# A change to a kernel

A Trainium2 kernel in Tile. Each change is traced through the code before it is run; then its result is given, and at the end why.

## The inputs

From the reference program:

~~~python
D_MODEL = 1024
BATCH = 1
SEQ = 256
DEPTH = 2
N_HEADS = 16
N_KV_HEADS = 4
HEAD_DIM = D_MODEL // N_HEADS
GROUP = N_HEADS // N_KV_HEADS
QKV_DIM = (N_HEADS + 2 * N_KV_HEADS) * HEAD_DIM
ROT_DIM = HEAD_DIM // 4
ROPE_THETA = 500000.0
MOBA_BLOCK = 256
MOBA_TOPK = 3
MOBA_QCHUNK = 16
SWA_WINDOW = 128
D_FF = 3584
N_EXPERTS = 8
TOP_K = 2
PLE_DIM = 256
LN_EPS = 1e-5
N_EVEN = (DEPTH + 1) // 2
N_ODD = DEPTH // 2
kernel_name = "moba_swa_sink_deepnorm_moe_hybrid"
_drawn_inputs = setup_inputs
def setup_inputs(seed: int = 0) -> dict:
    key = jax.random.key(seed)
    ks = jax.random.split(key, 20)
    f32 = jnp.float32
    beta = (8.0 * DEPTH) ** -0.25
    def nrm(k, shape, fan_in, scale=1.0):
        return jax.random.normal(k, shape, f32) * (scale * fan_in ** -0.5)
    x = jax.random.normal(ks[0], (BATCH, SEQ, D_MODEL), f32)
    p = jax.random.normal(ks[1], (DEPTH, BATCH, SEQ, PLE_DIM), f32)
    positions = jnp.broadcast_to(jnp.arange(SEQ, dtype=jnp.int32)[None, :], (BATCH, SEQ))
    w_qkv = nrm(ks[2], (DEPTH, D_MODEL, QKV_DIM), D_MODEL)
    w_o = nrm(ks[3], (DEPTH, N_HEADS * HEAD_DIM, D_MODEL), N_HEADS * HEAD_DIM, beta)
    ln_mix_g = 1.0 + 0.05 * jax.random.normal(ks[4], (DEPTH, D_MODEL), f32)
    ln_mix_b = 0.02 * jax.random.normal(ks[5], (DEPTH, D_MODEL), f32)
    ln_ffn_g = 1.0 + 0.05 * jax.random.normal(ks[6], (DEPTH, D_MODEL), f32)
    ln_ffn_b = 0.02 * jax.random.normal(ks[7], (DEPTH, D_MODEL), f32)
    sinks = 0.5 * jax.random.normal(ks[8], (N_ODD, N_HEADS), f32)
    w_ffn_gate = nrm(ks[9], (N_EVEN, D_MODEL, D_FF), D_MODEL)
    w_ffn_up = nrm(ks[10], (N_EVEN, D_MODEL, D_FF), D_MODEL)
    w_ffn_down = nrm(ks[11], (N_EVEN, D_FF, D_MODEL), D_FF, beta)
    w_router = nrm(ks[12], (N_ODD, D_MODEL, N_EXPERTS), D_MODEL)
    w_exp_gate = nrm(ks[13], (N_ODD, N_EXPERTS, D_MODEL, D_FF), D_MODEL)
    w_exp_up = nrm(ks[14], (N_ODD, N_EXPERTS, D_MODEL, D_FF), D_MODEL)
    w_exp_down = nrm(ks[15], (N_ODD, N_EXPERTS, D_FF, D_MODEL), D_FF, beta)
    w_ple_proj = nrm(ks[16], (DEPTH, PLE_DIM, D_MODEL), PLE_DIM, 0.5)
    w_ple_gate = nrm(ks[17], (DEPTH, D_MODEL, D_MODEL), D_MODEL)
    return {"x": x, "p": p, "positions": positions, "w_qkv": w_qkv, "w_o": w_o,
            "ln_mix_g": ln_mix_g, "ln_mix_b": ln_mix_b, "ln_ffn_g": ln_ffn_g, "ln_ffn_b": ln_ffn_b,
            "sinks": sinks, "w_ffn_gate": w_ffn_gate, "w_ffn_up": w_ffn_up, "w_ffn_down": w_ffn_down,
            "w_router": w_router, "w_exp_gate": w_exp_gate, "w_exp_up": w_exp_up, "w_exp_down": w_exp_down,
            "w_ple_proj": w_ple_proj, "w_ple_gate": w_ple_gate}
def setup_inputs(seed=0):
    import zlib
    import numpy as np
    out = dict(_drawn_inputs(seed))
    spreads = {}
    factors = {'sinks': 8.0}
    for name, (base, spread) in spreads.items():
        noise = np.random.default_rng([zlib.crc32(name.encode()), seed]).standard_normal(out[name].shape)
        drawn = base * np.exp(spread * noise) if base else spread * noise
        out[name] = __import__('jax').numpy.asarray(drawn.astype(out[name].dtype))
    for name, factor in factors.items():
        out[name] = (out[name] * factor).astype(out[name].dtype)
    return out
~~~

## The kernel

This version passes the check below. Parts that the changes do not touch are left out, as marked.

~~~python
import math
from contextlib import ExitStack, contextmanager
import numpy as np
import concourse.bass as bass
import concourse.tile as tile
from concourse import mybir
from concourse._compat import with_exitstack
from concourse.masks import make_identity
F32 = mybir.dt.float32
F32R = mybir.dt.float32r
BF16 = mybir.dt.bfloat16
I32 = mybir.dt.int32
# ... lines 13 to 17 left out
P = 128
D = 1024
S = 256
NT = S // P
KD = D // P
NH, NKV, DH = 16, 4, 64
NQ = NH * DH
NK = NKV * DH
QKV = NQ + 2 * NK
# ... lines 27 to 29 left out
DFF = 3584
NE = 8
PLE = 256
DEPTH = 2
EPS = 1e-5
ALPHA = (2.0 * DEPTH) ** 0.25
NEG = -1e30
# ... lines 37 to 67 stand in the diff
    const = ctx.enter_context(tc.tile_pool(name="const", bufs=1))
    act = ctx.enter_context(tc.tile_pool(name="act", bufs=1))
    wraw = ctx.enter_context(tc.tile_pool(name="wraw", bufs=1))
    whl = ctx.enter_context(tc.tile_pool(name="whl", bufs=1))
    ps = ctx.enter_context(tc.tile_pool(name="ps", bufs=1, space=PSUM))
    def acc_bank(name):
        return ps.tile([P, CB], F32, tag="acc", bufs=4, name=name)
    def gu_bank(name):
        return ps.tile([P, CB], F32, tag="gu", bufs=2, name=name)
    def tr_bank(name):
        return ps.tile([P, CB], F32, tag="tr", bufs=2, name=name)
# ... lines 79 to 113 stand in the diff
        pool, tag, size = ring_slot("hl")
        hi = pool.tile([P, 2048], F32R, tag=tag + "hi", bufs=size, name=f"hi_{name}")
        lo = pool.tile([P, 2048], F32R, tag=tag + "lo", bufs=size, name=f"lo_{name}")
        n = nk * cols
        pieces = [slice(i * piece, (i + 1) * piece) for i in range(n // piece)]
# ... lines 119 to 137 stand in the diff
        nc.tensor.matmul(o, xl, wh, start=False, stop=stop)
    def split_psum(hi, lo, src):
        nc.scalar.activation(hi, src, AF.Copy)
        nc.vector.tensor_tensor(lo, src, hi.bitcast(F32), op=ALU.subtract)
    @contextmanager
    def in_order(engines=("PE", "DVE", "Activation", "Pool")):
# ... lines 144 to 146 left out
        for e in engines:
            last = None
            for ins in traced[start:]:
                if ins.engine == getattr(mybir.EngineType, e):
                    if last is not None:
                        tc.add_manual_dep(ins, last.name, mybir.DependencyInfo(
# ... lines 153 to 155 left out
    for t in range(NT):
        x.append(act.tile([P, D], F32, tag=f"x{t}", name=f"x_in{t}"))
# ... lines 158 to 186 left out
    def rope_tables():
# ... lines 188 to 208 left out
        src = ang
        for n, cc in ((kh, c1), (kl, c1), (kh, c2), (kl, c2), (kk, c3)):
            nc.vector.scalar_tensor_tensor(r, n, -cc, src, op0=ALU.mult, op1=ALU.add)
            src = r
# ... lines 213 to 215 left out
        nc.vector.tensor_scalar(sinn[:, :, 0, :], sinn[:, :, 1, :], -1.0, None, op0=ALU.mult)
        nc.vector.tensor_scalar(kk, r, -1.0, None, op0=ALU.mult)
        nc.vector.tensor_tensor(kk, kk, r, op=ALU.max)
        nc.vector.tensor_scalar(kk, kk, -1.0, math.pi / 2, op0=ALU.mult, op1=ALU.add)
        nc.scalar.activation(cosd[:, :, 0, :], kk, AF.Sin)
        nc.vector.tensor_copy(cosd[:, :, 1, :], cosd[:, :, 0, :])
    def transposed(xt, t, name, bank=None):
        hi, lo = x_parts(t, name)
        for h in range(2):
            transpose_half(xt, hi, lo, h, (bank or tr_bank)(f"pt_{name}{t}{h}"))
        return hi, lo
    def x_parts(t, name):
        return [act.tile([P, KD, P], F32R, tag=f"xT{s}", bufs=2, name=f"xT{s}_{name}{t}") for s in "hl"]
    def transpose_half(xt, hi, lo, h, pt):
        for k in range(4):
            nc.tensor.transpose(pt[:, k * P:(k + 1) * P], xt[:, (4 * h + k) * P:(4 * h + k + 1) * P], ident)
# ... lines 232 to 242 stand in the diff
    def ln_stats(st, z, c):
        nc.vector.bn_stats(st[:, c, :], z[:, c * CB:(c + 1) * CB])
    def ln_scale(st, mv):
        nc.vector.bn_aggr(mv[:, 0:2], st.rearrange("p a b -> p (a b)"))
        nc.vector.tensor_scalar(mv[:, 2:3], mv[:, 1:2], EPS, None, op0=ALU.add)
        nc.gpsimd.tensor_tensor(mv[:, 3:4], mv[:, 2:3], mhalf, op=ALU.pow)
    def ln_center(z, xo, mv, lg, cs):
        nc.vector.scalar_tensor_tensor(xo[:, cs], z[:, cs], mv[:, 0:1], lg[:, cs], op0=ALU.subtract, op1=ALU.mult)
    def ln_shift(xo, mv, lb, cs):
        nc.vector.scalar_tensor_tensor(xo[:, cs], xo[:, cs], mv[:, 3:4], lb[:, cs], op0=ALU.mult, op1=ALU.add)
    halves = [slice(c * CB, (c + 1) * CB) for c in range(2)]
    def layer_norm(z, lg, lb, xo, t):
        st, mv = ln_tiles(t)
        for c in range(2):
            ln_stats(st, z, c)
        ln_scale(st, mv)
        for cs in halves:
            ln_center(z, xo, mv, lg, cs)
            ln_shift(xo, mv, lb, cs)
    def new_x(t, name):
        return act.tile([P, D], F32, tag=f"x{t}", name=f"{name}{t}")
    def ple_operands(i):
# ... lines 265 to 267 left out
        for t in range(NT):
            pt = tr_bank(f"plt{i}{t}")
# ... lines 270 to 273 left out
    def ple_proj(i, pT, unit):
        wh, wl = unit
        pj = {}
        for t in range(NT):
            for c in range(2):
                b = acc_bank(f"pj{i}{t}{c}")
                for k in range(2):
                    cs = slice(c * CB, (c + 1) * CB)
# ... lines 282 to 286 left out
    def mixer(i, x, xT, rest=None):
        odd = i % 2 == 1
        with tc.tile_pool(name=f"mix{i}", bufs=1, reuse_waits="tile") as mp:
            wq, wo = a["w_qkv"], a["w_o"]
            kT = []
            for h in range(2):
                b = xring.tile([P, 2, 2, 2, S], F32R, tag="xraw", bufs=2, name=f"kT{h}")
                kT.append((b[:, 0], b[:, 1]))
            kzb = xring.tile([P, 2048], F32, tag="xhi", bufs=1, name="kz")
# ... lines 296 to 298 left out
            qTb = xring.tile([P, NT, 2, 4, P], F32R, tag="xlo", bufs=1, name="qT")
            v = mp.tile([P, NT, NK], F32, name="v")
            for t in range(NT):
                nc.gpsimd.memset(kz[t], 0.0)
            if odd:
                sk = mp.tile([P, NH], F32, name="sk")
# ... lines 305 to 311 stand in the diff
                    wh, wl = us[k // 4]
                    mm3(b, xT[t][0][:, k, :], xT[t][1][:, k, :], wh[:, k % 4, :], wl[:, k % 4, :],
                        k == 0, k == KD - 1)
                return b
            def rope(xv, nh, t, name):
                tmp = rtmp[:, t]
                r = xv[:, :, 0:ROT].rearrange("p h (a d) -> p h a d", a=2)
                for s in range(2):
                    nc.vector.tensor_tensor(
                        tmp[:, :nh, s, :], r[:, :, 1 - s, :],
                        sinn[:, t, None, s, :].to_broadcast([P, nh, HALF]), op=ALU.mult)
                for s in range(2):
                    nc.vector.tensor_tensor(
                        r[:, :, s, :], r[:, :, s, :],
                        cosd[:, t, None, s, :].to_broadcast([P, nh, HALF]), op=ALU.mult)
                nc.vector.tensor_tensor(r, r, tmp[:, :nh], op=ALU.add)
            def keys(t, kv):
                nc.vector.tensor_copy(kz[t][:, :, DH:2 * DH], kv[:, 0:NK].rearrange("p (g d) -> p g d", g=NKV))
                nc.scalar.activation(v[:, t, :], kv[:, NK:2 * NK], AF.Copy)
                rope(kz[t][:, :, DH:2 * DH], NKV, t, "k")
            def key_parts(h):
                kTh, kTl = kT[h]
                for t in range(NT):
                    pt = tr_bank(f"kt{i}{h}{t}")
                    for gg in range(2):
                        for b in range(2):
                            c0 = DH if b == 0 else 0
                            nc.tensor.transpose(pt[:, (2 * gg + b) * P:(2 * gg + b + 1) * P],
                                                kz[t][:, 2 * h + gg, c0:c0 + P], ident)
# ... lines 341 to 349 stand in the diff
                rope(q, 8, t, "q")
                qTh, qTl = qTb[:, t, 0], qTb[:, t, 1]
                pt = tr_bank(f"qt{i}{h}{t}")
                for pr in range(4):
                    nc.tensor.transpose(pt[:, pr * P:(pr + 1) * P],
                                        q[:, 2 * pr:2 * pr + 2, :].rearrange("p h d -> p (h d)"), ident)
                split_psum(qTh, qTl, pt.rearrange("p (k t) -> p k t", k=4))
                qT[h, t] = qTh, qTl
            def scores(h, t, bank, pool):
                nkey = (t + 1) * P
                hb = CB // nkey
                qTh, qTl = qT[h, t]
                kTh, kTl = kT[h]
                sb = pool(f"s{i}{h}{t}{bank}")
                mask = m_own if t == 0 else m_two[i].rearrange("p a k -> p (a k)")
                npair = hb // 2
                for pp in range(npair):
                    pr = bank * npair + pp
                    g = pr // 2
                    o = sb[:, pp * 2 * nkey:(pp + 1) * 2 * nkey].rearrange("p (b k) -> p b k", b=2)
                    nc.tensor.matmul(o, qTh[:, pr, :], kTh[:, g, :, 0:nkey], start=pp == 0, stop=False)
                    nc.tensor.matmul(o, qTh[:, pr, :], kTl[:, g, :, 0:nkey], start=False, stop=False)
                    nc.tensor.matmul(o, qTl[:, pr, :], kTh[:, g, :, 0:nkey], start=False, stop=False)
                nc.tensor.matmul(sb, identb, mask[:, None, :].to_broadcast([P, hb, nkey]), start=False, stop=True)
                h0 = h * 8 + bank * hb
                s3 = sb.rearrange("p (h k) -> p h k", h=hb)
                sm = mp.tile([P, 3, 4], F32, tag="sm", bufs=4, name="sm")
                nm, su, rs = sm[:, 0, :hb], sm[:, 1, :hb], sm[:, 2, :hb]
                nc.vector.tensor_reduce(nm, s3, axis=AX.X, op=ALU.max, negate=True)
                if odd:
                    es = mp.tile([P, 4], F32, tag="es", bufs=4, name="es")
# ... lines 381 to 387 stand in the diff
                if odd:
                    nc.vector.tensor_tensor(su, su, es[:, :hb], op=ALU.add)
                nc.vector.reciprocal(rs, su)
                for hh in range(hb):
                    nc.vector.tensor_scalar(pm[:, hh * nkey:(hh + 1) * nkey], pm[:, hh * nkey:(hh + 1) * nkey],
                                            rs[:, hh:hh + 1], None, op0=ALU.mult)
                pt = tr_bank(f"pt{i}{h}{t}{bank}")
# ... lines 395 to 405 stand in the diff
                    for kt in range(t + 1):
                        for b in range(2):
                            hl = 2 * pr + b
                            bank, hh = hl // hb, hl % hb
                            g = (h * 8 + hl) // 4
                            nc.tensor.matmul(ob[b * DH:(b + 1) * DH, pr * P:(pr + 1) * P],
                                             v[:, kt, g * DH:(g + 1) * DH], PT[h, t, bank][:, hh * (t + 1) + kt, :],
                                             start=kt == 0, stop=kt == t)
                split_psum(aTs[t][0][:, 4 * h:4 * h + 4, :], aTs[t][1][:, 4 * h:4 * h + 4, :],
                           ob.rearrange("p (k t) -> p k t", k=4))
            def attend(h, t, pools):
                n = 2 * (t + 1)
                for bank in range(n):
                    scores(h, t, bank, pools[bank])
                values(h, t)
            warm = mp.tile([P, 1], F32, name="warm")
            nc.scalar.activation(warm, mhalf, AF.Exp)
            kvu = q_units(2)
            if rest:
                rest()
            q0u = q_units(0)
            for t in range(NT):
# ... lines 428 to 436 stand in the diff
            for t in range(NT):
                queries(0, t, qb[t])
            key_parts(1)
            pT = ple_operands(i)
            attend(0, 0, [acc_bank] * 2)
# ... lines 442 to 445 left out
            pj = ple_proj(i, pT, pp)
            attend(1, 0, [gu_bank] * 2)
            attend(1, 1, [gu_bank, gu_bank, acc_bank, acc_bank])
            xo, xT = [], []
            for t in range(NT):
                ob = [acc_bank(f"ob{i}{t}{c}") for c in range(2)]
                for h in range(2):
                    for c in range(2):
                        wh, wl = us[h, c]
                        for k in range(4):
                            mm3(ob[c], aTs[t][0][:, 4 * h + k, :], aTs[t][1][:, 4 * h + k, :],
                                wh[:, k, :], wl[:, k, :], h == 0 and k == 0, h == 1 and k == 3)
                z = residual(x, ob, t)
                xn = new_x(t, "xm")
                layer_norm(z, lg, lb, xn, t)
                xo.append(xn)
                xT.append(transposed(xn, t, f"b{i}"))
# ... lines 463 to 469 stand in the diff
            us[m] = [w_unit(src, h * 4 * P, 4, DFF, f * CB, CB, f"{m}{name}{f}{h}", piece=piece) for h in range(2)]
        order = [(m, n) for m in "gu" for n in range(len(toks))]
        if by_token:
            order.sort(key=lambda v: v[1])
        sg, hs = {}, {}
        for m, n in order:
            xh, xl = toks[n]
            b = gu_bank(f"{m}{name}{f}{n}")
            for k in range(KD):
                wh, wl = us[m][k // 4]
                mm3(b, xh[:, k, :], xl[:, k, :], wh[:, k % 4, :], wl[:, k % 4, :], k == 0, k == KD - 1)
            if m == "g":
                sg[n] = hb["sg"][(f + n) % 2]
                nc.scalar.activation(sg[n], b, AF.Silu)
            else:
                hs[n] = hb["h"][(f + n) % 2]
                nc.vector.tensor_tensor(hs[n], b, sg[n], op=ALU.mult)
        return hs
    def h_parts(fp, hv, name, bufs=2):
        pt = tr_bank(f"ht{name}")
        for j in range(4):
            nc.tensor.transpose(pt[:, j * P:(j + 1) * P], hv[:, j * P:(j + 1) * P], ident)
        return h_split(fp, pt, bufs)
    def h_split(fp, pt, bufs):
        hh = fp.tile([P, 4, P], F32R, tag="hTh", bufs=bufs, name="hTh")
        hl = fp.tile([P, 4, P], F32R, tag="hTl", bufs=bufs, name="hTl")
        split_psum(hh, hl, pt.rearrange("p (k t) -> p k t", k=4))
        return hh, hl
    def down_units(wd, off, f, name):
        src = dram(wd, off, [[1, 1]])
        return [w_unit(src, f * CB + h * 2 * P, 2, D, 0, D, f"d{name}{f}{h}") for h in range(2)]
    def down(ob, parts, us, f):
        for k in range(4):
            for c in range(2):
                down_step(ob, parts, us, f, k, c)
    def down_step(ob, parts, us, f, k, c, by_col=False):
        hh, hl = parts
        if by_col:
            wh, wl = (v[:, k, :] for v in us[c])
        else:
            wh, wl = (v[:, k % 2, halves[c]] for v in us[k // 2])
        mm3(ob[c], hh[:, k, :], hl[:, k, :], wh, wl, f == 0 and k == 0, f == NFC - 1 and k == 3)
    def residual(x, ob, t):
        z = act.tile([P, D], F32, tag=f"z{t}", name=f"z{t}")
        for c in range(2):
            cs = slice(c * CB, (c + 1) * CB)
            nc.vector.scalar_tensor_tensor(z[:, cs], x[t][:, cs], ALPHA, ob[c], op0=ALU.mult, op1=ALU.add)
        return z
    def dense_ffn(i, x, xT):
        j = i // 2
# ... lines 520 to 526 stand in the diff
            for f in range(NFC):
                hs = gate_up(hb, a["w_ffn_gate"], a["w_ffn_up"], off, f, xT, f"f{i}", f in (0, NFC - 1))
                if prev is not None:
# ... lines 530 to 536 stand in the diff
                down(ob[t], prev[t], us, NFC - 1)
                z = residual(x, ob[t], t)
# ... lines 539 to 545 stand in the diff
    iota8 = const.tile([P, NE], F32, name="iota8")
    nc.gpsimd.iota(iota8, pattern=[[1, NE]], base=0, channel_multiplier=0, allow_small_or_imprecise_dtypes=True)
    before = const.tile([P, P], BF16, name="before")
    nc.gpsimd.memset(before, 1.0)
    nc.gpsimd.affine_select(before, before, pattern=[[1, P]], compare_op=ALU.is_gt, fill=0.0,
# ... lines 551 to 553 left out
    def router_parts(j):
        wr = const.tile([P, KD, NE], F32, name="wr")
        nc.sync.dma_start(wr, a["w_router"][j].rearrange("(k p) e -> p k e", p=P))
        wrh = const.tile([P, KD, NE], F32R, name="wrh")
        wrl = const.tile([P, KD, NE], F32R, name="wrl")
        nc.scalar.activation(wrh, wr, AF.Copy)
        nc.vector.tensor_tensor(wrl, wr, wrh.bitcast(F32), op=ALU.subtract)
        return wrh, wrl
    def route(i, xT, rp, wrh, wrl):
# ... lines 563 to 578 left out
        for t in range(NT):
# ... lines 580 to 592 left out
            oh = rp.tile([P, 2, NE], F32, name=f"oh{t}")
# ... lines 594 to 600 left out
            gates.append(g)
            selb.append(sb)
            pp = tr_bank(f"pp{t}")
            nc.tensor.matmul(pp[:, :NE], before, sb, start=True, stop=t == 0)
            if t == 1:
                nc.tensor.matmul(pp[:, :NE], ones, selb[0], start=False, stop=True)
            p1 = rp.tile([P, NE], F32, name=f"p1{t}")
            nc.vector.scalar_tensor_tensor(p1, pp[:, :NE], 1.0, sb, op0=ALU.add, op1=ALU.mult)
            pos1.append(p1)
        pc = tr_bank("cnt")
        for t in range(NT):
            nc.tensor.matmul(pc[:, :NE], ones, selb[t], start=t == 0, stop=t == NT - 1)
        most = rp.tile([P, 1], F32, name="most")
        nc.vector.tensor_reduce(most, pc[:, :NE], axis=AX.X, op=ALU.max)
        mosti = rp.tile([P, 1], I32, name="mosti")
        nc.vector.tensor_copy(mosti, most)
        return gates, pos1, mosti
    def moe(i, x, xT, router, pj):
# ... lines 619 to 634 stand in the diff
                return b
            def h_buffers():
                got = {}
                for t, n in enumerate(("sg", "h")):
                    b = act.tile([P, 2, CB], F32, tag=f"x{t}", name=n)
                    got[n] = [b[:, 0, :], b[:, 1, :]]
                return got
            gb = [first_gate(0)]
            gates, pos1, most = route(i, xT, rp, *router)
            xs = []
            for t in range(NT):
# ... lines 646 to 656 stand in the diff
            def first_chunk(e0):
                xh, xl, _, pe = e0
                g = acc_bank("sgg")
                for t in range(NT):
                    nc.tensor.matmul(g, pe[t].bitcast(F32), hb["sg"][t], start=t == 0, stop=t == NT - 1)
                nc.scalar.activation(hb["h"][1], g, AF.Copy)
                b = gu_bank("ue00")
                gate_mm(b, (xh, xl), first_u, range(KD))
                nc.vector.tensor_tensor(hb["h"][0], b, hb["h"][1], op=ALU.mult)
                return [hb["h"][0]]
            def gather(fp, e, p1):
                pe = []
                for t in range(NT):
                    q = fp.tile([P, C], F32R, tag=f"pe{t}", bufs=2, name=f"pe{t}")
                    nc.vector.tensor_scalar(q, iota1, p1[t][:, e:e + 1], None, op0=ALU.is_equal)
                    pe.append(q)
                out2 = []
                for s in range(2):
                    g = act.tile([P, KD, P], F32R, tag=("xTh", "xTl")[s], bufs=2, name=f"xe{s}_{e}")
                    for h in range(2):
                        pg = tr_bank(f"pg{e}{s}{h}")
                        for k in range(4):
                            ks = slice((4 * h + k) * P, (4 * h + k + 1) * P)
                            for t in range(NT):
                                nc.tensor.matmul(pg[:, k * C:(k + 1) * C], xs[t][s][:, ks], pe[t],
                                                 start=t == 0, stop=t == NT - 1)
                        dst = g[:, 4 * h:4 * h + 4, :].rearrange("p k t -> p (k t)")
                        if s == 0:
                            nc.scalar.activation(dst, pg, AF.Copy)
                        else:
                            nc.vector.tensor_copy(dst, pg)
                    out2.append(g)
                pt = tr_bank(f"ppt{e}")
                for t in range(NT):
                    nc.tensor.transpose(pt[:, t * P:(t + 1) * P], pe[t].bitcast(F32), ident)
                peT = fp.tile([P, NT, P], F32R, tag="peT", bufs=2, name="peT")
                nc.scalar.activation(peT.rearrange("p a b -> p (a b)"), pt[:, :NT * P], AF.Copy)
                return out2[0], out2[1], peT, pe
            def scatter_parts(fp, ob, c):
                oh = fp.tile([P, CB], F32R, tag="oh", bufs=1, name="oh")
                ol = fp.tile([P, CB], F32R, tag="ol", bufs=1, name="ol")
                split_psum(oh, ol, ob[c])
                return oh, ol
            def scatter_mm(sp, peT, parts, t):
                for n, o in enumerate(parts):
                    nc.tensor.matmul(sp, peT[:, t, :], o, start=n == 0, stop=n == 1)
            def scatter_add(sp, e, peT, parts, c, t):
                scatter_mm(sp, peT, parts, t)
                scatter_sum(sp, e, c, t)
            def scatter_sum(sp, e, c, t):
                nc.vector.scalar_tensor_tensor(y[t][:, halves[c]], sp, gates[t][:, e:e + 1], y[t][:, halves[c]],
                                               op0=ALU.mult, op1=ALU.add)
            def scatter(fp, e, ob, peT):
                for c in range(2):
                    parts = scatter_parts(fp, ob, c)
                    for t in range(NT):
                        scatter_add(tr_bank(f"sp{e}{c}{t}"), e, peT, parts, c, t)
            def experts(fp, p1, name, first=None):
                got = {0: gather(fp, 0, p1)}
                prev = None
                pend = None
                def finish(prev):
                    pe, pf, parts, ob = prev
                    us = down_units(a["w_exp_down"], (j * NE + pe) * D * DFF, pf, f"{name}{pe}")
                    down(ob, parts, us, pf)
                    return (pe, ob) if pf == NFC - 1 else None
                for e in range(NE):
                    xh, xl = got[e][:2]
                    off = (j * NE + e) * D * DFF
                    ob = [acc_bank(f"eo{name}{e}{c}") for c in range(2)]
                    for f in range(NFC):
                        ready = first is not None and e == 0 and f == 0
# ... lines 729 to 736 stand in the diff
                        if prev is not None:
                            pend = finish(prev)
                        parts = h_parts(fp, hs[0], f"{name}{e}{f}")
                        prev = (e, f, parts, ob)
                        if f == 3 and e + 1 < NE:
                            got[e + 1] = gather(fp, e + 1, p1)
                if first is not None:
                    return prev[2], prev[3], got[NE - 1][2]
                pend = finish(prev)
                scatter(fp, pend[0], pend[1], got[pend[0]][2])
            def ending(parts, ob, peT, oparts, xo, sig):
# ... lines 748 to 758 stand in the diff
                    for k in range(4):
                        down_step(ob, parts, us, f, k, 0, True)
                    turn["hl"] = 0
                    us.append(w_split(raws[1]))
                    pg = [w_parts(r, CB) for r in raws[2:5]]
                    o0 = oparts(ob, 0)
                    high, low = [p[1] for p in pg], [p[2] for p in pg]
                    for n in range(4):
                        high[0](n)
                    low[0](0)
                    for k in range(2):
                        down_step(ob, parts, us, f, k, 1, True)
                    scatter_add(sp[0][0], e, peT, o0, 0, 0)
                    scatter_mm(sp[1][0], peT, o0, 1)
                    low[0](1)
                    for k in range(2, 4):
                        down_step(ob, parts, us, f, k, 1, True)
                    o1 = oparts(ob, 1)
                    ln_stats(st0, y[0], 0)
# ... lines 778 to 792 stand in the diff
                        ln_shift(xo[0], mv0, lb, cs)
                    scatter_sum(sp[1][0], e, 0, 1)
                    transpose_half(xo[0], *xh[0], 0, tr_bank("c00"))
                    scatter_sum(sp[1][1], e, 1, 1)
                    transpose_half(xo[0], *xh[0], 1, tr_bank("c01"))
                    turn["hl"] = 1
                    pg.append(w_parts(raws[5], CB))
                    units = [p[0] for p in pg]
                    for n in range(4):
# ... lines 802 to 808 stand in the diff
                    b = [acc_bank(f"pl{c}") for c in range(2)]
                    gate_mm(b[0], xh[0], units[:2], range(KD))
                    s = gate_sigmoid(b[0], sig(0, 0))
                    gate_mm(b[1], xh[0], units[2:], range(5))
                    for cs in halves:
                        ln_center(y[1], xo[1], mv1, lg, cs)
                    for cs in halves:
                        ln_shift(xo[1], mv1, lb, cs)
                    for h in range(2):
                        transpose_half(xo[1], *xh[1], h, gu_bank(f"c1{h}"))
                    gate_mm(b[1], xh[0], units[2:], range(5, KD))
# ... lines 820 to 844 stand in the diff
                        q = fp.tile([P, NE], F32, name=f"pos2{t}")
# ... lines 846 to 853 stand in the diff
    def gate_mm(b, xT, units, ks):
        xh, xl = xT
        for u in range(2):
            steps = [k for k in ks if k // 4 == u]
            wh, wl = units[u]
            for k in steps:
                nc.tensor.matmul(b, xh[:, k, :], wh[:, k % 4, :], start=k == 0, stop=False)
                nc.tensor.matmul(b, xh[:, k, :], wl[:, k % 4, :], start=False, stop=False)
            for k in steps:
                nc.tensor.matmul(b, xl[:, k, :], wh[:, k % 4, :], start=False, stop=k == KD - 1)
# ... lines 864 to 866 left out
    def gate_out(x, t, cs, s, pj, emit):
        nc.vector.tensor_tensor(s, s, pj, op=ALU.mult)
        nc.vector.tensor_tensor(x[t][:, cs], s, x[t][:, cs], op=ALU.add)
        if emit:
            nc.sync.dma_start(out[0, t * P:(t + 1) * P, cs], x[t][:, cs])
    def ple_token(x, t, xT, pj, us, sig, emit):
        for c in range(2):
            s = sig(t, c)
            parts = 2 if emit and (t, c) == (NT - 1, 1) else 1
            n = CB // parts
            for m in range(parts):
                b = acc_bank(f"pg{t}{c}{m}")[:, :n]
                cs = slice(m * n, (m + 1) * n)
# ... lines 880 to 887 left out
    for i in range(DEPTH):
# ... lines 889 to 894 left out
        else:
            x = dense_ffn(i, x, xT)
            us = [w_unit(*b) for b in ple_gate_blocks(i)]
            xT = [transposed(x[t], t, f"c{i}") for t in range(NT)]
            for t in range(NT):
                ple_token(x, t, xT[t], pj, us, lambda t, c: act.tile([P, CB], F32, tag=f"z{t}", name="sig"), False)
# ... lines 901 to 918 left out
~~~

## The check

Each version is built for the chip and then run in the instruction-level simulator with its race detector on. The run must end, and the outputs must be finite and agree with the reference within bounds. A version can fail by a data race, a semaphore race, a deadlock, NaN or inf, wrong values, a read of memory that it has not written, or a refusal by the build. The simulator fills memory that was never written with NaN and refuses most reads of bytes that still belong to an earlier tile. Tile gives a tile its slot at its first write; tiles of one tag take their slots in the order in which the code first writes them, while other ready work may be reordered; a deadlock over slots is found when the kernel is built.

## Change 1, to the kernel above

~~~diff
--- before.py
+++ after.py
@@ -37,31 +37,10 @@
 CB = 512
 NFC = DFF // CB
 C = 128
-RAW, HL = 3, 4
-PIECE = 1024
-Q_PIECE = 512
-WO_PIECE = 1024
-PM = 2
-MOWN = False
-FFN3 = True
-HTB = 2
-KEEP = False
-POOL = False
-OWN_FIRST = False
-LAZY = True
-XLO = "v"
-FP = 512
-SGC = True
-NB = 1
-PRE = "vvv"
-POST = "gvgv"
-LP = 512
-LP2 = 512
-TF = True
-def ENG(nc, e):
-    return {"v": nc.vector, "g": nc.gpsimd}[e]
-ACT_PT = True
-FP2 = 1024
+XHL = False
+Z = True
+L = True
+DLX = False
 @with_exitstack
 def trunk(ctx: ExitStack, tc: tile.TileContext, a: dict, out: bass.AP):
     nc = tc.nc
@@ -79,35 +58,30 @@
     def dram(t, offset, ap):
         return bass.AP(tensor=t.tensor, offset=t.offset + offset, ap=ap)
     xring = ctx.enter_context(tc.tile_pool(name="xring", bufs=1))
-    standing = (wraw, "raw", RAW, whl, "", HL)
-    second = (xring, "xraw", 2, xring, "x", 1)
-    rings = [standing]
-    turn = {"raw": 0, "hl": 0}
+    standing = [(wraw, "raw", 3)], [(whl, "", 4)]
+    second = [(xring, "xraw", 2)], [(xring, "x", 1)]
+    rings = {}
+    turn = {}
+    def use_rings(raw, hl):
+        rings["raw"], rings["hl"] = raw, hl
+        turn["raw"] = turn["hl"] = 0
     def ring_slot(kind):
-        n = turn[kind]
+        k = turn[kind] % sum(z[2] for z in rings[kind])
         turn[kind] += 1
-        sizes = [r[:3] if kind == "raw" else r[3:] for r in rings]
-        if kind == "hl" and OWN_FIRST:
-            sizes.reverse()
-        k = n % sum(z[2] for z in sizes)
-        for z in sizes:
+        for z in rings[kind]:
             if k < z[2]:
                 return z
             k -= z[2]
-    def use_rings(*r):
-        rings[:] = r
-        turn["raw"] = turn["hl"] = 0
-    def keep(ins):
-        return tc.keep_in_program_order(ins) if KEEP else ins
+    use_rings(*standing)
     def w_load(src, row0, nk, width, col0, cols, name, parts=1):
         pool, tag, size = ring_slot("raw")
         raw = pool.tile([P, 2048], F32, tag=tag, bufs=size, name=f"raw_{name}")
         m = nk // parts
         for i in range(parts):
-            keep(nc.sync.dma_start(
+            nc.sync.dma_start(
                 raw[:, i * m * cols:(i + 1) * m * cols].rearrange("p (k c) -> p k c", c=cols),
                 dram(src, (row0 + i * m * P) * width + col0, [[width, P], [P * width, m], [1, cols]]),
-            ))
+            )
         return raw, nk, cols, name
     def w_parts(loaded, piece):
         raw, nk, cols, name = loaded
@@ -119,19 +93,19 @@
         def high(i):
             cs = pieces[i]
             nc.scalar.activation(hi[:, cs], raw[:, cs], AF.Copy)
-        def low(i, on=nc.vector):
+        def low(i):
             cs = pieces[i]
-            on.tensor_tensor(lo[:, cs], raw[:, cs], hi[:, cs].bitcast(F32), op=ALU.subtract)
+            nc.vector.tensor_tensor(lo[:, cs], raw[:, cs], hi[:, cs].bitcast(F32), op=ALU.subtract)
         return (hi[:, :n].rearrange("p (k c) -> p k c", c=cols),
                 lo[:, :n].rearrange("p (k c) -> p k c", c=cols)), high, low
-    def w_split(loaded, piece=PIECE, on=None):
+    def w_split(loaded, piece=1024):
         unit, high, low = w_parts(loaded, piece)
         for i in range(loaded[1] * loaded[2] // piece):
             high(i)
-            low(i, on or nc.vector)
+            low(i)
         return unit
-    def w_unit(*args, parts=1, piece=PIECE, on=None):
-        return w_split(w_load(*args, parts=parts), piece, on)
+    def w_unit(*args, piece=1024):
+        return w_split(w_load(*args), piece)
     def mm3(o, xh, xl, wh, wl, start, stop):
         nc.tensor.matmul(o, xh, wh, start=start, stop=False)
         nc.tensor.matmul(o, xh, wl, start=False, stop=False)
@@ -232,11 +206,10 @@
         v = pt.rearrange("p (k t) -> p k t", k=4)
         split_psum(hi[:, 4 * h:4 * h + 4, :], lo[:, 4 * h:4 * h + 4, :], v)
     def ln_params(g, b, i):
-        lg = act.tile([P, D], F32, tag="lng", name="lng")
-        lb = act.tile([P, D], F32, tag="lnb", name="lnb")
-        nc.sync.dma_start(lg, dram(g, i * D, [[0, P], [1, D]]))
-        nc.sync.dma_start(lb, dram(b, i * D, [[0, P], [1, D]]))
-        return lg, lb
+        ln = act.tile([P, 2, D], F32, tag="ln", name="ln")
+        for m, v in enumerate((g, b)):
+            nc.sync.dma_start(ln[:, m], dram(v, i * D, [[0, P], [1, D]]))
+        return ln[:, 0], ln[:, 1]
     def ln_tiles(t):
         return (act.tile([P, 2, nc.vector.BN_STATS_DIM], F32, tag=f"st{t}", name="st"),
                 act.tile([P, 4], F32, tag=f"mv{t}", name="mv"))
@@ -305,7 +278,7 @@
                 nc.sync.dma_start(sk, dram(a["sinks"], (i // 2) * NH, [[0, P], [1, NH]]))
             def q_units(j):
                 src = dram(wq, i * D * QKV, [[1, 1]])
-                return [w_unit(src, h * 4 * P, 4, QKV, j * CB, CB, f"qkv{i}{j}{h}", piece=Q_PIECE) for h in range(2)]
+                return [w_unit(src, h * 4 * P, 4, QKV, j * CB, CB, f"qkv{i}{j}{h}", piece=512) for h in range(2)]
             def project(j, us, t):
                 b = gu_bank(f"qkv{i}{j}{t}")
                 for k in range(KD):
@@ -341,9 +314,6 @@
                     split_psum(kTh[:, :, :, t * P:(t + 1) * P], kTl[:, :, :, t * P:(t + 1) * P],
                                pt.rearrange("p (g b t) -> p g b t", g=2, b=2))
             aTs, qT, PT = {}, {}, {}
-            if not LAZY:
-                for t in range(NT):
-                    aTs[t] = [mp.tile([P, KD, P], F32R, name=f"aT{s}{t}") for s in "hl"]
             def queries(h, t, bank):
                 q = mp.tile([P, 8, DH], F32, tag="q", bufs=2, name="q")
                 nc.scalar.activation(q.rearrange("p h d -> p (h d)"), bank, AF.Copy, scale=DH ** -0.5)
@@ -381,7 +351,7 @@
                     nc.vector.scalar_tensor_tensor(nm, sk[:, h0:h0 + hb], -1.0, nm, op0=ALU.mult, op1=ALU.min)
                     nc.vector.tensor_tensor(es[:, :hb], sk[:, h0:h0 + hb], nm, op=ALU.add)
                     nc.scalar.activation(es[:, :hb], es[:, :hb], AF.Exp)
-                pm = mp.tile([P, CB], F32, tag="pm", bufs=PM, name="pm")
+                pm = mp.tile([P, CB], F32, tag="pm", bufs=2, name="pm")
                 for hh in range(hb):
                     nc.scalar.activation(pm[:, hh * nkey:(hh + 1) * nkey], s3[:, hh, :], AF.Exp,
                                          bias=nm[:, hh:hh + 1], accum_out=su[:, hh:hh + 1])
@@ -395,11 +365,11 @@
                 for b in range(4):
                     nc.tensor.transpose(pt[:, b * P:(b + 1) * P], pm[:, b * P:(b + 1) * P], ident)
                 w = mp.tile([P, 4, P], F32, tag="pT", bufs=4, name="pT")
-                (nc.scalar.copy if bank % 2 or ACT_PT else nc.vector.tensor_copy)(w.rearrange("p b t -> p (b t)"), pt)
+                nc.scalar.copy(w.rearrange("p b t -> p (b t)"), pt)
                 PT[h, t, bank] = w
             def values(h, t):
                 hb = CB // ((t + 1) * P)
-                if LAZY and h == 0:
+                if h == 0:
                     aTs[t] = [mp.tile([P, KD, P], F32R, name=f"aT{s}{t}") for s in "hl"]
                 ob = tr_bank(f"o{i}{h}{t}")
                 for pr in range(4):
@@ -428,9 +398,9 @@
                 keys(t, project(2, kvu, t))
             qb = [project(0, q0u, t) for t in range(NT)]
             q1u = q_units(1)
-            pp = w_unit(dram(a["w_ple_proj"], i * PLE * D, [[1, 1]]), 0, 2, D, 0, D, f"pp{i}", piece=WO_PIECE)
+            pp = w_unit(dram(a["w_ple_proj"], i * PLE * D, [[1, 1]]), 0, 2, D, 0, D, f"pp{i}")
             src = dram(wo, i * D * D, [[1, 1]])
-            us = {(h, c): w_unit(src, h * 4 * P, 4, D, c * CB, CB, f"wo{i}{h}{c}", piece=WO_PIECE)
+            us = {(h, c): w_unit(src, h * 4 * P, 4, D, c * CB, CB, f"wo{i}{h}{c}")
                   for h in range(2) for c in range(2)}
             lg, lb = ln_params(a["ln_mix_g"], a["ln_mix_b"], i)
             key_parts(0)
@@ -463,7 +433,7 @@
         return xo, xT, pj
     def buffers(fp):
         return {k: [fp.tile([P, CB], F32, name=f"{k}{n}") for n in range(2)] for k in ("sg", "h")}
-    def gate_up(hb, wg, wu, off, f, toks, name, by_token=False, piece=PIECE):
+    def gate_up(hb, wg, wu, off, f, toks, name, by_token=False, piece=1024):
         us = {}
         for m, w in (("g", wg), ("u", wu)):
             src = dram(w, off, [[1, 1]])
@@ -520,7 +490,7 @@
         off = j * D * DFF
         lg, lb = ln_params(a["ln_ffn_g"], a["ln_ffn_b"], i)
         with tc.tile_pool(name=f"ffn{i}", bufs=1, reuse_waits="tile") as fp:
-            use_rings(standing, second, *([(fp, "yraw", 0, fp, "y", 1)] if FFN3 else []))
+            use_rings(standing[0] + second[0], standing[1] + second[1] + [(fp, "y", 1)])
             hb = buffers(fp)
             ob = [[acc_bank(f"fo{i}{t}{c}") for c in range(2)] for t in range(NT)]
             prev = None
@@ -530,7 +500,7 @@
                     us = down_units(a["w_ffn_down"], off, f - 1, f"f{i}")
                     for t in range(NT):
                         down(ob[t], prev[t], us, f - 1)
-                prev = [h_parts(fp, hs[t], f"{i}{f}{t}", HTB) for t in range(NT)]
+                prev = [h_parts(fp, hs[t], f"{i}{f}{t}") for t in range(NT)]
             us = down_units(a["w_ffn_down"], off, NFC - 1, f"f{i}")
             xo = []
             for t in range(NT):
@@ -539,7 +509,7 @@
                 xn = new_x(t, "xf")
                 layer_norm(z, lg, lb, xn, t)
                 xo.append(xn)
-            use_rings(standing)
+            use_rings(*standing)
         return xo
     iota1 = const.tile([P, C], F32, name="iota1")
     nc.gpsimd.iota(iota1, pattern=[[1, C]], base=1, channel_multiplier=0, allow_small_or_imprecise_dtypes=True)
@@ -617,18 +587,15 @@
         return gates, pos1, mosti
     def moe(i, x, xT, router, pj):
         j = i // 2
-        y = [act.tile([P, D], F32, tag=f"z{t}", name=f"y{t}") for t in range(NT)]
+        y = x
         with tc.tile_pool(name=f"route{i}", bufs=1, reuse_waits="tile") as rp:
-            use_rings(standing, second)
-            if MOWN:
-                turn["hl"] = HL
-            if MOWN:
-                turn["hl"] = HL
+            use_rings(standing[0] + second[0] + ([(rp, "zraw", 1)] if Z else []) + ([(act, "ln", 1)] if L else [])
+                      + ([] if XHL else [(xring, "xhi", 1), (xring, "xlo", 1)]), standing[1] + (second[1] if XHL else []))
             off = j * NE * D * DFF
             first = {m: [w_load(dram(w, off, [[1, 1]]), h * 4 * P, 4, DFF, 0, CB, f"{m}e00{h}") for h in range(2)]
                      for m, w in (("g", a["w_exp_gate"]), ("u", a["w_exp_up"]))}
-            us0 = [w_split(v, FP) for v in first["g"]]
-            first_u = [w_split(v, FP) for v in first["u"]]
+            us0 = [w_split(v, 512) for v in first["g"]]
+            first_u = [w_split(v, 512) for v in first["u"]]
             def first_gate(t):
                 b = gu_bank(f"ge00{t}")
                 gate_mm(b, xT[t], us0, range(KD))
@@ -643,14 +610,13 @@
             gates, pos1, most = route(i, xT, rp, *router)
             xs = []
             for t in range(NT):
-                hi = rp.tile([P, D], F32R, name=f"xhi{t}")
-                lo = rp.tile([P, D], F32R, name=f"xlo{t}")
+                hi, lo = ((rp if t == 0 else act).tile([P, D], F32R, tag=f"z{n}", name=f"x{n}{t}") for n in range(2))
                 nc.scalar.activation(hi, x[t], AF.Copy)
-                (nc.vector if XLO == "v" else nc.gpsimd).tensor_tensor(lo, x[t], hi.bitcast(F32), op=ALU.subtract)
+                nc.vector.tensor_tensor(lo, x[t], hi.bitcast(F32), op=ALU.subtract)
                 xs.append((hi, lo))
             gb.append(first_gate(1))
             for t in range(NT):
-                nc.scalar.mul(y[t], x[t], ALPHA)
+                nc.scalar.mul(x[t], x[t], ALPHA)
             hb = h_buffers()
             for t in range(NT):
                 nc.scalar.activation(hb["sg"][t], gb[t], AF.Silu)
@@ -729,8 +695,7 @@
                         if ready:
                             hs = first(got[0])
                         else:
-                            hs = gate_up(hb, a["w_exp_gate"], a["w_exp_up"], off, f, [(xh, xl)], f"{name}{e}",
-                                         piece=FP2 if first is not None and e == 0 and f == 1 else PIECE)
+                            hs = gate_up(hb, a["w_exp_gate"], a["w_exp_up"], off, f, [(xh, xl)], f"{name}{e}")
                         if pend is not None:
                             scatter(fp, pend[0], pend[1], got[pend[0]][2])
                             pend = None
@@ -748,11 +713,16 @@
                 e, f = NE - 1, NFC - 1
                 src = dram(a["w_exp_down"], (j * NE + e) * D * DFF, [[1, 1]])
                 blocks = [(src, f * CB, 4, D, c * CB, CB, f"dl{c}") for c in range(2)]
-                raws = [w_load(*b, parts=n) for b, n in zip(blocks + ple_gate_blocks(i), (1, 2, 1, 1, 1, 1))]
+                turn["raw"] = 0
+                raws = [w_load(*b, parts=n) for b, n in zip(blocks, (1, 2))]
+                lg, lb = ln_params(a["ln_ffn_g"], a["ln_ffn_b"], i)
+                pgb = ple_gate_blocks(i)
+                raws += [w_load(*b) for b in pgb[:3]]
+                turn["raw"] = 0
+                raws.append(w_load(*pgb[3]))
                 (st0, mv0), (st1, mv1) = (ln_tiles(t) for t in range(NT))
                 xh = [x_parts(t, f"c{i}") for t in range(NT)]
                 sp = [[tr_bank(f"sl0{c}") for c in range(2)], [gu_bank(f"sl1{c}") for c in range(2)]]
-                pool = nc.gpsimd if POOL else nc.vector
                 with in_order():
                     turn["hl"] = 1
                     us = [w_split(raws[0])]
@@ -778,15 +748,15 @@
                     scatter_add(sp[0][1], e, peT, o1, 1, 0)
                     scatter_mm(sp[1][1], peT, o1, 1)
                     ln_stats(st0, y[0], 1)
-                    low[0](2, pool)
-                    low[0](3, pool)
+                    low[0](2)
+                    low[0](3)
                     for m in (1, 2):
                         for n in range(4):
                             high[m](n)
-                    low[1](0, pool)
+                    low[1](0)
                     ln_scale(st0, mv0)
                     for n in range(1, 4):
-                        low[1](n, pool)
+                        low[1](n)
                     for cs in halves:
                         ln_center(y[0], xo[0], mv0, lg, cs)
                     for cs in halves:
@@ -802,7 +772,7 @@
                         pg[3][1](n)
                     for n in range(4):
                         low[2](n)
-                        pg[3][2](n, pool)
+                        pg[3][2](n)
                     for c in range(2):
                         ln_stats(st1, y[1], c)
                     ln_scale(st1, mv1)
@@ -820,25 +790,21 @@
                     gate_out(xo, 0, halves[0], s, pj[0, 0], True)
                     gate_out(xo, 0, halves[1], gate_sigmoid(b[1], sig(0, 1)), pj[0, 1], True)
                     ple_token(xo, 1, xh[1], pj, units, sig, True)
-                return units
-            def finish(us, sig):
-                xo = []
+                return units, lg, lb
+            def finish(us, lg, lb, xo, sig):
                 for t in range(NT):
-                    xn = new_x(t, "xf")
-                    layer_norm(y[t], lg, lb, xn, t)
-                    xo.append(xn)
+                    layer_norm(y[t], lg, lb, xo[t], t)
                 for t in range(NT):
                     ple_token(xo, t, transposed(xo[t], t, f"c{i}"), pj, us, sig, True)
-            lg, lb = ln_params(a["ln_ffn_g"], a["ln_ffn_b"], i)
             with tc.tile_pool(name=f"moe{i}", bufs=1, reuse_waits="tile") as fp:
                 def sig(t, c):
                     return fp.tile([P, CB], F32, tag=("oh", "ol")[c], bufs=1, name="sig")
                 parts, ob, peT = experts(fp, pos1, "e", first_chunk)
-                xo = [new_x(t, "xf") for t in range(NT)]
+                xo = rp.tile([P, NT, D], F32, tag="zraw", bufs=1, name="xf")
+                xo = [xo[:, t] for t in range(NT)]
                 us = ending(parts, ob, peT, lambda *v: scatter_parts(fp, *v), xo, sig)
                 with tc.If(nc.values_load(most[0:1, 0:1], min_val=0, max_val=S) > C):
-                    use_rings(second)
-                    turn["raw"] = turn["hl"] = 0
+                    use_rings(*second)
                     hb = h_buffers()
                     pos2 = []
                     for t in range(NT):
@@ -846,8 +812,8 @@
                         nc.vector.tensor_scalar(q, pos1[t], float(C), None, op0=ALU.subtract)
                         pos2.append(q)
                     experts(fp, pos2, "m")
-                    finish(us, sig)
-            use_rings(standing)
+                    finish(*us, xo, sig)
+            use_rings(*standing)
     def ple_gate_blocks(i):
         src = dram(a["w_ple_gate"], i * D * D, [[1, 1]])
         return [(src, h * 4 * P, 4, D, c * CB, CB, f"pg{i}{c}{h}") for c in range(2) for h in range(2)]
~~~

### Trace

1. The diff, hunk by hunk.
   - Constants: the old switches go; `XHL`, `Z`, `L` and `DLX` arrive. `DLX` has no printed use.
   - Rings: `rings` becomes a dict of slot lists, one for raw and one for hl. `keep`, `on` and the `w_unit` `parts` argument go.
   - `ln_params`: two 4 KiB tiles (`lng`, `lnb`) become one 8 KiB tile, tag `ln`.
   - Mixer: constants are inlined, the copy of `pt` is always on ScalarE, and `aTs` is lazy as before.
   - `dense_ffn`: same rings in the new form.
   - `moe`: `y = x` replaces two `act` tiles of tags `z0`, `z1`. The raw ring gains `zraw`, `ln`, `xhi`, `xlo`; hl has four slots. `xs` takes tags `z0`, `z1` in `rp` for t=0 and in `act` for t=1. ALPHA is applied in place.
   - `ending`, `finish`: `lg`, `lb` are loaded late, `xo` is a tile of tag `zraw`, and the signature of `finish` changes.

2. Old switches. `PM`, `HTB`, `FP`, `FP2` become 2, 2, 512 and 1024. `HTB` was 2 and `h_parts` has `bufs=2` as default. `FP2` and `PIECE` were both 1024. `POOL` was False, so `pool` was `nc.vector`. `ACT_PT` was True, so `nc.scalar.copy` was already chosen. These close as equal. The old `ENG` users may lie in left-out lines; no printed line needs them.

3. Ring arithmetic. `standing = [(wraw, "raw", 3)], [(whl, "", 4)]` is a tuple of two lists. `use_rings(*standing)` sets both and zeroes both turns. `k = turn[kind] % sum(...)`: for raw with size 3, turns 0, 1, 2, 3 give slots 0, 1, 2, 0. In the dense layer raw is 3+2=5 and hl is 4+1+1=6, as before, when `yraw` had size 0. `ring_slot` returns a triple, which `w_load` and `w_parts` unpack. Closed.

4. Raw ring in `moe`: `Z` and `L` are True and `XHL` is False, so the list is raw×3, xraw×2, zraw, ln, xhi, xlo: 9 slots. `first` takes turns 0 to 3. Turn 5 gives `(rp, "zraw", 1)`, turn 6 `(act, "ln", 1)`, turns 7 and 8 the `xring` tags. A raw tile is 2048×4 = 8192 bytes, and `ln` is 2×1024×4 = 8192, so that tag does not grow. `kz` and `qT` are also 8192 bytes (2×2×4×128×4 for `qT`) and belong to the mixer, whose last reads precede. Closed.

5. Space. `act` loses nothing and gains nothing: 4+4 KiB becomes 8 KiB. `rp` held four 4 KiB `xhi`/`xlo` tiles, 16 KiB; it now holds `z0`, `z1` at 4 KiB each and `zraw` at 8 KiB, again 16 KiB. There is no printed growth, so no refusal for space appears.

6. `xs`. For t=0 the tags are `z0`, `z1` in `rp`. For t=1 they are `z0`, `z1` in `act`, each 4 KiB with one buffer. Does an earlier `z{t}` tile still live there? The mixer's `z = residual(x, ob, t)` is last read by `layer_norm(z, lg, lb, xn, t)`, before `moe` begins, and `y` no longer uses those tags. `xs[1]` holds the slots to the last gather, and no printed line in `moe` asks for `act` tags `z0` or `z1` again. Closed.

7. Where does `y` live now? `y = x`, and the mixer builds that list with `xn = new_x(t, "xm")`, where `new_x` is `act.tile([P, D], F32, tag=f"x{t}", ...)`. No `bufs` is given and `act` has `bufs=1`. So `xm0` owns the only slot of tag `x0` and `xm1` the only slot of tag `x1`. Lines 889 to 894, the call, are left out; the printed mixer return and the untouched call leave no sign of another source for `x`.

8. Who else asks for those tags? `h_buffers` lies between the hunks at 617 and 643 and is unchanged: `b = act.tile([P, 2, CB], F32, tag=f"x{t}", name=n)`. With `enumerate(("sg", "h"))`, `sg` wants tag `x0` and `h` wants tag `x1`. Formerly this was sound: `nc.scalar.mul(y[t], x[t], ALPHA)` was the last read of `x[t]`, after which both slots were free, and `y` stood in `z0`, `z1`.

9. The new sequence by hand.
   - `nc.scalar.mul(x[0], x[0], ALPHA)` and the same for t=1 write `xm0` and `xm1` in place.
   - `hb = h_buffers()` names `sg` and `h`.
   - `nc.scalar.activation(hb["sg"][0], gb[0], AF.Silu)` is the first write of `sg`. It needs the slot of `x0`, so it must wait for the release of `xm0`.
   - The release of `xm0` depends on all its accessors. Among them is `scatter_sum`: `nc.vector.scalar_tensor_tensor(y[t][:, halves[c]], sp, gates..., y[t][:, halves[c]], ...)`, and in `ending` `ln_stats(st0, y[0], 0)` and `ln_center(y[0], xo[0], mv0, lg, cs)`.
   - The scatter of expert 0 consumes `ob`, built by `down` from `h_parts(fp, hs[0], ...)`. For f=0, `hs` is `[hb["h"][0]]`, which `first_chunk` computes from `g`, whose matmuls read `hb["sg"][t]`.
   
   Thus the write of `sg` waits for `xm0`, and the last use of `xm0` waits for a value computed from `sg`. That is a cycle.

10. Does the second tag escape? `hb["h"][1]` is first written by `nc.scalar.activation(hb["h"][1], g, AF.Copy)` and needs the slot of `x1`, held by `xm1`. `y[1]` is read by `scatter_sum(sp[1][0], e, 0, 1)` and by `ln_stats(st1, y[1], c)`, both downstream of `h`. It is the same cycle on tag `x1`.

11. Could scheduling break it? Reordering cannot put a scatter before the hidden values it sums, as these are true data dependencies. Only one slot exists per tag. Could `sg` instead overwrite `xm0`, giving wrong values? The slot is handed over only on release, so the wait stands.

12. Remaining places, briefly. `ending` loads the `ln` tile after `turn["raw"] = 0`, with `raws` on slots 0 and 1. The next three loads take slots 2, 3 and 4, then the turn returns to 0, whose earlier reader `w_split(raws[0])` precedes the split of `raws[5]` in `in_order`. `xo` in `zraw` takes its slot after the last expert weight there. `units, lg, lb` unpack into `finish(us, lg, lb, xo, sig)` through `*us`. In the conditional block `h_buffers` asks for `x0`, `x1` again while `y` is summed and then read by `finish`: a second form of the same cycle.

13. Weighing. The slot cycle on `x0` and `x1` is certain on every schedule and is met when the build allocates slots, before anything runs. No space or operand refusal was found ahead of it. The forecast is a deadlock found at build.

Verdict before the run: it deadlocks (chance of passing: 3 in 100).

### Result

The version deadlocked.

~~~text
DeadlockException: Deadlock detected!
Tile raw_ge030_4463 (needed by I-4464, InstDMACopy from kernel.py::81) is waiting for a slot of tag 'xhi' of pool 'xring' (bufs=1); all of that tag's slots are held by raw_ue011_4221.
Tile raw_ge031_4471 (needed by I-4472, InstDMACopy from kernel.py::81) is waiting for a slot of tag 'xlo' of pool 'xring' (bufs=1); all of that tag's slots are held by raw_de000_4281.
Tile sg_4098 (needed by I-4100, InstActivation from kernel.py::622) is waiting for a slot of tag 'x0' of pool 'act' (bufs=1); all of that tag's slots are held by xm0_3763.
Tile raw_de011_4422 (needed by I-4423, InstDMACopy from kernel.py::81) is waiting for a slot of tag 'ln' of pool 'act' (bufs=1); all of that tag's slots are held by raw_ue010_4213.
Tile raw_ue030_4479 (needed by I-4480, InstDMACopy from kernel.py::81) is waiting for a slot of tag 'raw' of pool 'wraw' (bufs=3); all of that tag's slots are held by raw_de001_4289, raw_ge020_4330, raw_ge021_4338.
Tile hi_ue010_4215 (needed by I-4217, InstActivation from kernel.py::95) is waiting for a slot of tag 'hi' of pool 'whl' (bufs=4); all of that tag's slots are held by hi_ge010_4199, hi_ge011_4207, hi_ue000_3904, hi_ue001_3914.
Tile pe0_5604 (needed by I-5605, InstTensorScalarPtr from kernel.py::637) is waiting for a slot of tag 'pe0' (without tag= or offset=, a tile's tag is its name) of pool 'moe1' (bufs=2); all of that tag's slots are held by pe0_4105, pe0_4596.
Tile pe1_5606 (needed by I-5607, InstTensorScalarPtr from kernel.py::637) is waiting for a slot of tag 'pe1' (without tag= or offset=, a tile's tag is its name) of pool 'moe1' (bufs=2); all of that tag's slots are held by pe1_4107, pe1_4598.
Tile ue00_4162 (needed by I-4163, InstMatmult from kernel.py::826) is waiting for a slot of tag 'gu' of pool 'ps' (bufs=2); all of that tag's slots are held by ge000_3924, ge001_4071.
[cut]
~~~

## Trying a fix

Step 9 found it, and step 12 its form in the conditional block: `sg_4098` waits for `x0` of `act`, held by `xm0_3763`, which is now `y[0]`. The listing is cut. A repair needs 8 KiB outside `x0` and `x1`; `zraw` offers it without growth.

~~~diff
--- before.py
+++ after.py
@@ -39,5 +39,5 @@
 C = 128
 XHL = False
-Z = True
+Z = False
 L = True
 DLX = False
@@ -604,5 +604,5 @@
                 got = {}
                 for t, n in enumerate(("sg", "h")):
-                    b = act.tile([P, 2, CB], F32, tag=f"x{t}", name=n)
+                    b = rp.tile([P, 2, CB], F32, tag=f"hx{t}", name=n)
                     got[n] = [b[:, 0, :], b[:, 1, :]]
                 return got
@@ -792,5 +792,8 @@
                     ple_token(xo, 1, xh[1], pj, units, sig, True)
                 return units, lg, lb
-            def finish(us, lg, lb, xo, sig):
+            def late_x():
+                return [rp.tile([P, D], F32, tag=f"hx{t}", name=f"xf{t}") for t in range(NT)]
+            def finish(us, lg, lb, sig):
+                xo = late_x()
                 for t in range(NT):
                     layer_norm(y[t], lg, lb, xo[t], t)
@@ -801,6 +804,5 @@
                     return fp.tile([P, CB], F32, tag=("oh", "ol")[c], bufs=1, name="sig")
                 parts, ob, peT = experts(fp, pos1, "e", first_chunk)
-                xo = rp.tile([P, NT, D], F32, tag="zraw", bufs=1, name="xf")
-                xo = [xo[:, t] for t in range(NT)]
+                xo = late_x()
                 us = ending(parts, ob, peT, lambda *v: scatter_parts(fp, *v), xo, sig)
                 with tc.If(nc.values_load(most[0:1, 0:1], min_val=0, max_val=S) > C):
@@ -813,5 +815,5 @@
                         pos2.append(q)
                     experts(fp, pos2, "m")
-                    finish(*us, xo, sig)
+                    finish(*us, sig)
             use_rings(*standing)
     def ple_gate_blocks(i):
~~~

Two 4 KiB tags replace the 8 KiB `zraw`, so `rp` keeps its total. `y` alone holds `x0` and `x1`. The outputs follow the last `sg` and `h` in the new tags; the conditional block takes fresh hidden tiles, then fresh outputs. The raw ring drops to eight slots. The other waits in the cut message should be consequences of `sg`. What remains is a hidden fault in the long ring or in left-out lines; passing is likelier. Chance of passing: 80 in 100.

The patched version passed the check.

The run confirms that the hidden tiles in `hx0` and `hx1` of `rp` break the cycle; the patched version was not run on a chip. The patch takes the cycle out of the code and adds no manual dependency. It gives up `zraw` as a raw slot, so the ring falls from nine slots to eight, while `y = x` stays. The new tags in `h_buffers` also remove step 12's form in the conditional block. The call of `late_x` in `finish` guards against a new cycle: the outputs of `ending` now hold `hx0` and `hx1`, so the hidden tiles of the conditional block wait for their release, and `finish` may not write those old output tiles afterwards. No run tested the patch without `Z = False`, so that line is not proven necessary.

## Why change 1 failed

Tile releases a tile only after all its accessors, and a tag with `bufs=1` has no second slot. A new tile of that tag therefore may not feed a later use of the old one, be it a read or a write. The rule comes from the wait in the message and from the trace's account of release. Before the change, `nc.scalar.mul(y[t], x[t], ALPHA)` put the sums into `z0` and `z1`, so the tiles in `x0` and `x1` had had their last read when `h_buffers` took those tags.

On a chip. The build stops while the instructions are being ordered, so no program exists and nothing reaches a chip.

The trace in hindsight. The forecast before the run was right, and step 9 decided it. Step 7 rested on the left-out call that hands the mixer's list to `moe`; the holder named in the message settles it. Step 10's cycle on `x1` and the second form in step 12 follow from the code, but no printed message line shows either. The patched version has neither, since the hidden tiles and the outputs stand in tags that `y` does not hold. Step 4's nine raw slots are eight in the patched version, so its pass does not test the ring with `zraw` in it.

To carry over. When a change replaces a copy by an alias to save space, list every later tile of the old tensor's tag, and check, for as many slots as `bufs` gives, whether its first write must wait for the alias's release while the alias's last read or write depends on that first write, through data or through another tile's wait.
